# A change to a kernel

A Trainium2 kernel in Tile. Each change is traced through the code before it is run; then its result is given, and at the end why.

## The inputs

From the reference program:

~~~python
D_MODEL = 1024
BATCH = 1
SEQ = 256
DEPTH = 1
MEM_LEN = 256
DA_HEADS = 4
DA_HEAD_DIM = 64
DA_V_DIM = 2 * DA_HEAD_DIM
DA_QK_WIDTH = DA_HEADS * 2 * DA_HEAD_DIM
DA_WIDTH = DA_HEADS * DA_V_DIM
RW_HEADS = 4
RW_HEAD_DIM = 64
RW_WIDTH = RW_HEADS * RW_HEAD_DIM
RW_DECAY_LORA = 64
RW_AAA_LORA = 64
RW_GATE_LORA = 128
RW_COLS = 3 * RW_WIDTH + RW_DECAY_LORA + RW_AAA_LORA + RW_GATE_LORA
MEM_HEADS = 4
MEM_HEAD_DIM = 64
MEM_WIDTH = MEM_HEADS * MEM_HEAD_DIM
D_MIX = DA_WIDTH + RW_WIDTH + MEM_WIDTH
D_IN = 2 * DA_QK_WIDTH + DA_WIDTH + RW_COLS + MEM_WIDTH
Q_BLOCK = 128
N_GROUPS = 4
EXPERTS_PER_GROUP = 4
N_EXPERTS = N_GROUPS * EXPERTS_PER_GROUP
TOP_K_IN_GROUP = 2
D_EXPERT = 512
RMS_EPS = 1e-6
RW_GN_EPS = 64e-5
MASK_VALUE = -1e30
DEPTH_2 = 2
HEAD_DIM = 64
N_HEADS = D_MODEL // HEAD_DIM
A_HEADS = N_HEADS // 2
A_BRANCHES = ((128, 1), (512, 4), (2048, 16))
B_HEADS = N_HEADS - A_HEADS
B_Q_RANK = D_MODEL // 4
IDX_HEADS = 8
IDX_DIM = 32
TOPK_MAX = 256
def setup_inputs(seed=0):
    out = dict(first_inputs(seed))
    for name, value in second_inputs(seed + 1).items():
        if name != "x":
            out[name + "_2"] = value
    return out
def setup_inputs(seed=0):
    import zlib
    import numpy as np
    out = dict(_drawn_inputs(seed))
    spreads = {}
    factors = {'da_lambda_q2': 2.722,
     'da_lambda_k2': 22.514,
     'rw_w2': 22.561,
     'rw_k_k': 23.313,
     'rw_k_a': 3.92,
     'rw_gn_w': 18.435,
     'rw_gn_b': 29.231,
     'mem_norm': 7.357,
     'mem_q_norm': 7.652,
     'mem_k_norm': 8.0,
     'b_group_router': 15.965,
     'b_expert_router': 30.75,
     'final_g_2': 23.823,
     'hyb_cq_g_2': 49.007,
     'swa_sinks_2': 11.321,
     'da_q_norm': 8.0,
     'da_k_norm': 5.717,
     'da_lambda_q1': 46.376,
     'da_lambda_k1': 64.0,
     'da_subln': 6.274,
     'ffn_norm': 6.031,
     'norm_g_2': 2.695,
     'rel_bias_table_2': 3.867}
    for name, (base, spread) in spreads.items():
        noise = np.random.default_rng([zlib.crc32(name.encode()), seed]).standard_normal(out[name].shape)
        drawn = base * np.exp(spread * noise) if base else spread * noise
        out[name] = jnp.asarray(drawn.astype(out[name].dtype))
    for name, factor in factors.items():
        out[name] = (out[name] * factor).astype(out[name].dtype)
    return out
~~~

## The kernel

This version passes the check below. Parts that the changes do not touch are left out, as marked.

~~~python
import itertools
import math
from contextlib import ExitStack, contextmanager
import numpy as np
import concourse.bacc as _bacc
import concourse.bass as bass
import concourse.tile as _tile
from concourse import mybir
from concourse.bass_utils import run_bass_kernel_spmd as _run
F32 = mybir.dt.float32
F32R = mybir.dt.float32r
BF16 = mybir.dt.bfloat16
I32 = mybir.dt.int32
U32 = mybir.dt.uint32
AF = mybir.ActivationFunctionType
OP = mybir.AluOpType
AX = mybir.AxisListType
PSUM = bass.MemoryType.PSUM
DRAM = bass.MemoryType.DRAM
T = 256
D = 1024
# ... lines 22 to 24 left out
class Net:
    def __init__(self, ctx, tc, I):
        self.ctx, self.tc, self.nc, self.I = ctx, tc, tc.nc, I
        nc = self.nc
        self.const = ctx.enter_context(tc.tile_pool(name="const", bufs=1))
        self.wk = ctx.enter_context(tc.tile_pool(name="wk", bufs=2))
        self.dram = ctx.enter_context(tc.tile_pool(name="dram", bufs=1, space=DRAM))
        self.raw0 = ctx.enter_context(tc.tile_pool(name="raw0", bufs=RAW))
        self.ahead, self.lo = [], nc.vector
        self.n = 0
        self.setup()
    def nm(self, s):
        self.n += 1
        return f"{s}_{self.n}"
# ... lines 39 to 45 left out
    def acc(self):
        return self.bank("acc")
    def trp(self):
        return self.bank("tr")
# ... lines 50 to 53 left out
        self.ident = self.const.tile([128, 128], F32, name="ident")
        nc.gpsimd.memset(self.ident, 1.0)
        nc.gpsimd.affine_select(self.ident, self.ident, pattern=[[-1, 128]], compare_op=OP.is_equal,
                                fill=0.0, base=0, channel_multiplier=1)
# ... lines 58 to 61 left out
    def col(self, name, i=0, n=1):
        o = COLS[name][0]
        return self.cols[:, o + i:o + i + n]
    def load(self, src, pieces=1):
        if self.ahead:
            return self.ahead.pop(0)
        r = next(self.ring).tile([128, 4096], F32, name=self.nm("raw"), tag="raw")
# ... lines 69 to 80 left out
    def mm3(self, out, a, b, start, stop):
        mm = self.nc.tensor.matmul
        mm(out, a[0], b[0], start=start, stop=False)
        mm(out, a[0], b[1], start=False, stop=False)
        mm(out, a[1], b[0], start=False, stop=stop)
    def rstd(self, ss, eps, out=None):
        r = self.wk.tile([128, ss.shape[-1]], F32, name=self.nm("rstd"), tag="rstd", bufs=8) if out is None else out
        self.nc.gpsimd.tensor_scalar(r, ss, eps, None, OP.add)
        self.nc.gpsimd.tensor_tensor(r, r, self.mhalf.to_broadcast(list(r.shape)), OP.pow)
        return r
    def prep(self, h, gain, into=None):
        nc = self.nc
        xh, xl = into or (self.wk.tile([128, 8, T], F32R, name=self.nm(n), tag=n, bufs=1) for n in ("xh", "xl"))
        for t in range(2):
            for a in range(2):
                ps = self.trp()
                for i in range(4):
                    k = a * 4 + i
                    nc.tensor.transpose(ps[:, i * 128:(i + 1) * 128], h[t][:, k * 128:(k + 1) * 128], self.ident)
                p3 = ps.rearrange("p (k t) -> p k t", k=4)
                xf = self.wk.tile([128, 4, 128], F32, name=self.nm("xf"), tag="xf")
                g = self.col(gain, a * 4, 4)
                nc.vector.tensor_tensor(xf, p3, g.unsqueeze(2).to_broadcast([128, 4, 128]), OP.mult)
                dh = xh[:, a * 4:a * 4 + 4, t * 128:(t + 1) * 128]
                dl = xl[:, a * 4:a * 4 + 4, t * 128:(t + 1) * 128]
                nc.scalar.copy(dh, xf)
                (nc.vector if a else nc.gpsimd).tensor_tensor(dl, xf, dh.bitcast(F32), OP.subtract)
        rs = []
        for t in range(2):
            sq = self.wk.tile([128, D], BF16, name=self.nm("sq"), tag="sq", bufs=1)
            ss = self.wk.tile([128, 1], F32, name=self.nm("ss"), tag="ss", bufs=4)
            nc.scalar.activation(sq, h[t], AF.Square, scale=1.0 / 32, accum_out=ss)
            rs.append(self.rstd(ss, 1e-6))
        return xh, xl, rs
# ... lines 115 to 134 left out
    def weights(self, extra, nsplit):
        with ExitStack() as st:
            pools = [self.raw0] * RAW
            if extra:
                pools += [st.enter_context(self.tc.tile_pool(name=self.nm("raw"), bufs=extra))] * extra
            if nsplit:
                self.wsp = st.enter_context(self.tc.tile_pool(name=self.nm("wsp"), bufs=nsplit))
            self.ring = itertools.cycle(pools)
            yield
# ... lines 144 to 150 left out
    def ffn(self, h, idx):
        nc = self.nc
        xh, xl, rs = self.prep(h, f"ffn_g{idx}")
# ... lines 154 to 156 left out
        for j in range(6):
# ... lines 158 to 167 left out
            for t in range(2):
# ... lines 169 to 175 left out
                p3 = ps[:, :n].rearrange("p (k t) -> p k t", t=128)
# ... lines 177 to 179 left out
        src = [wsrc[11 + b][:, :(4 if b < 5 else 2) * 1024] for b in range(6)]
        return self.project_back(src, hh, hl, h, range(22), TAILS[idx], scale=0.5)
# ... lines 182 to 185 left out
        ps = self.trp()
# ... lines 187 to 191 left out
    def load_bias(self, h0):
        b = self.ph.tile([128, 4, T], F32, name=self.nm("bias"), tag="bias", bufs=2)
        v = self.bvec
        src = bass.AP(v.tensor, v.offset + h0 * BL, [[1, 128], [BL, 4], [1, T]])
        self.nc.scalar.dma_start(b, src)
        return b
    def row_bc(self, cols):
        nc = self.nc
        ps = self.trp()
        for t in range(2):
            nc.tensor.transpose(ps[:, t * 128:(t + 1) * 128], cols[t].to_broadcast([128, 128]), self.ident)
        bc = self.wk.tile([128, T], F32, name=self.nm("bc"), tag="bc", bufs=2)
# ... lines 204 to 207 left out
        ps = [self.split(w[:, k * n:min(k + kk, nk) * n]) for k in range(0, nk, kk)]
# ... lines 209 to 218 left out
    def projT(self, get, xh, xl, nk=8, c0=0):
        ps = self.acc()
# ... lines 221 to 223 left out
    def projN(self, get, c0, n, xh, xl, first=False):
# ... lines 225 to 230 left out
    def attn_scores(self, qT, kT, biases, sink=None, raw=False):
        nc, wk = self.nc, self.ph
        out, dens = [], []
        for e in range(2):
# ... lines 235 to 239 left out
            nm = wk.tile([128, 2], F32, name=self.nm("nm"), tag="nm", bufs=4)
            den = wk.tile([128, 2], F32, name=self.nm("den"), tag="den", bufs=4)
            for b, sl in ((0, slice(0, 128)), (1, slice(128, 384))):
                nc.vector.tensor_tensor_reduce(s[:, sl], ps[:, sl], biases[e][b], -1.0, 3.0e38, OP.add, OP.min,
                                               nm[:, b:b + 1])
                nc.scalar.activation(s[:, sl], s[:, sl], AF.Exp, bias=nm[:, b:b + 1], scale=-1.0,
                                     accum_out=den[:, b:b + 1])
            if sink is not None:
                es = wk.tile([128, 2], F32, name=self.nm("es"), tag="es", bufs=4)
# ... lines 249 to 257 left out
    def attn_out(self, s2, v, vcol, oh, ol, j):
        nc, wk = self.nc, self.ph
        po = self.acc()
        for e in range(2):
            r = slice(64 * e, 64 * e + 64)
            pt = self.trp()
# ... lines 264 to 279 left out
    def project_back(self, wsrc, xh, xl, h, order, tail, scale=None, tags=("acc",) * 4):
# ... lines 281 to 284 left out
        for b, src in enumerate(wsrc):
# ... lines 286 to 316 left out
    def swa(self, h):
        nc = self.nc
        W = self.I["swa"]
        xh, xl, rs = self.prep(h, "swa_g")
        bc = self.row_bc(rs)
# ... lines 322 to 345 left out
    def hyb(self, h):
        nc, wk = self.nc, self.ph
        W = self.I["hyb"]
# ... lines 349 to 352 left out
        xh, xl, rs = self.prep(h, "hyb_g")
        bc = self.row_bc(rs)
# ... lines 355 to 360 left out
        for t in range(2):
            sq = self.wk.tile([128, D], BF16, name=self.nm("sq"), tag="sq", bufs=1)
            ss = self.wk.tile([128, 1], F32, name=self.nm("ss"), tag="ss", bufs=4)
# ... lines 364 to 370 left out
            p3 = ps[:, :256].rearrange("p (k t) -> p k t", k=2)
            xf = self.wk.tile([128, 4, 128], F32, name=self.nm("xf"), tag="xf")
# ... lines 373 to 392 left out
        for hd in range(8):
# ... lines 394 to 400 left out
            rl = wk.tile([128, 384], F32, name=self.nm("rl"), tag="sc", bufs=4)
# ... lines 402 to 408 left out
        for b, sl, _ in blocks:
# ... lines 410 to 445 left out
    def mixers(self, x):
        nc, wk = self.nc, self.ph
        c1 = wk.tile([128, NC1], F32, name="c1", tag="c1", bufs=1)
        self.c1 = c1
        self.cm = self.const.tile([128, NCM], F32, name="cm")
        xh, xl, rs = self.prep(x, "attn_g")
        bc = self.row_bc(rs)
        W = self.I["win"]
        nc.scalar.dma_start(self.cm, self.I["colsm"])
        rw = self.rwkv_inputs(W, xh, xl, bc)
# ... lines 456 to 502 left out
        for t in range(2):
# ... lines 504 to 507 left out
            p3 = ps[:, :256].rearrange("p (j t) -> p j t", j=2)
            nc.scalar.copy(oh[:, 4:6, ts], p3)
            nc.vector.tensor_sub(ol[:, 4:6, ts], p3, oh[:, 4:6, ts].bitcast(F32))
        W = self.I["wout"]
# ... lines 512 to 515 left out
    def sb(self, shape, tag, bufs=1, cls="a"):
        n = int(np.prod(shape))
        for size, count in CLASSES[cls]:
# ... lines 519 to 544 left out
    def rwkv(self, rw):
        nc = self.nc
        sb = lambda shape, tag, bufs=1: self.sb(shape, tag, cls="r")
        mm, tr = nc.tensor.matmul, nc.tensor.transpose
# ... lines 549 to 560 left out
        for src, bank, rows in ((zp, zp, slice(0, 64)), (ap, ap, slice(64, 128))):
            for hp in range(2):
                mm(bank[:, hp * T:hp * T + T], wa2[rows, hp * 128:hp * 128 + 128], xwa[rows], start=True, stop=True)
        kk, sq = sb([2, T], "kk"), sb([2, T], "kksq")
# ... lines 565 to 602 left out
        for hp in range(2):
            S, A, K = sg[:, hp, :], a[:, hp, :], kk[:, hp, :]
# ... lines 605 to 614 left out
        tiles = lambda z: [z[:, 0, :], z[:, 1, :]]
# ... lines 616 to 623 left out
        N0T, X, XT, N2, N2T, N4 = (sb([8, 64], z) for z in ("N0T", "X", "XT", "N2", "N2T", "N4"))
        hs = [slice(0, 4), slice(4, 8)]
        of = [(par, hp, e, slice(64 * par, 64 * par + 64), slice(64 * e, 64 * e + 64))
              for hp in range(2) for e in range(2) for par in range(2)]
        ck = lambda t, par: slice((2 * t + par) * 64, (2 * t + par) * 64 + 64)
        def against_kr(t, src, dst, banks):
            p3 = [b.rearrange("p (i t) -> p i t", i=4) for b in banks]
# ... lines 631 to 640 left out
        def chunks(t, bank, lhsT, rhs):
            p3 = bank.rearrange("p (i c) -> p i c", c=64)
# ... lines 643 to 651 left out
        for t in range(2):
            s = hs[t]
            p3 = [b[:, :256].rearrange("p (i c) -> p i c", c=64) for b in banks]
# ... lines 655 to 683 left out
        for name, src, dst in (("off16", v, Vn), ("off32", None, KC), ("off64", nbT, NBn)):
            QT = sb([8, 64], "QT")
            G = sb([8, 64], "G")
# ... lines 687 to 711 left out
        for t in range(2):
            p3 = self.rkb().rearrange("p (i c) -> p i c", c=128)
# ... lines 714 to 737 left out
        for c in (1, 2):
            ps = self.rkb()
            nxt = sb([2, 64], "S")
            for e in range(2):
                es = slice(64 * e, 64 * e + 64)
# ... lines 743 to 770 left out
        act.activation(xg, xg, AF.Tanh, scale=0.5)
# ... lines 772 to 775 left out
        g, gw, gc = sb([8, 64], "g"), sb([8, 64], "gw"), sb([8, 64], "gc")
# ... lines 777 to 786 left out
        py, pe = self.rkb(), [self.rkb(), self.rkb()]
        for t in range(2):
            s = hs[t]
            p3 = py[:, t * 256:t * 256 + 256].rearrange("p (i c) -> p i c", c=64)
# ... lines 791 to 816 left out
    def head_norm(self, x, nh, out, eps=1e-6):
        nc = self.nc
        sq = self.sb([512], "hsq", 1)
        n = nh * 64
        nc.scalar.activation(sq[:, :n], x, AF.Square, scale=0.125)
        ss = self.sb([8], "hss", 2)
# ... lines 823 to 838 left out
    def diff_consts(self):
        nc, sb = self.nc, self.sb
        pos = sb([2 + T], "pos").bitcast(I32)
# ... lines 842 to 856 left out
        nc.vector.tensor_tensor(nlam, ls[:, 1:2], ls[:, 0:1], OP.subtract)
        nc.vector.tensor_scalar(nlam, nlam, -(0.8 - 0.6 * math.exp(0.0)), None, OP.add)
        return dist, nlam
    def diff_attn(self, qT, kT, v, dist, nlam, oh, ol):
        nc, sb = self.nc, self.sb
        parts = ((0, slice(0, 128)), (1, slice(128, 384)))
        po = [None, None]
# ... lines 864 to 874 left out
        def second(h, s):
            pt = self.trp()
            for i in range(3):
                nc.tensor.transpose(pt[:, i * 128:(i + 1) * 128], s[:, i * 128:(i + 1) * 128], self.ident)
            pT = sb([384], "pT", 2)
            nc.scalar.copy(pT, pt[:, :384])
            hs = slice(128 * h, 128 * h + 128)
            if h == 0:
                po[:] = [self.acc(), self.acc()]
            nc.tensor.matmul(po[0][:, hs], pT[:, 0:128], v[0][:, hs], start=True, stop=True)
            nc.tensor.matmul(po[1][:, hs], pT[:, 128:256], v[0][:, hs], start=True, stop=False)
            nc.tensor.matmul(po[1][:, hs], pT[:, 256:384], v[1][:, hs], start=False, stop=True)
        self.staggered(4, first, second)
        for t in range(2):
            o = sb([512], "do", 1)
            nc.scalar.copy(o, po[t])
            sq = sb([512], "hsq", 1)
            nc.scalar.activation(sq, o, AF.Square, scale=128.0 ** -0.5)
            ss = sb([8], "hss", 2)
            v4 = lambda z: z.rearrange("p (h c) -> p h c", h=4)
            nc.vector.tensor_reduce(ss[:, :4], v4(sq), AX.X, OP.add)
            self.rstd(ss[:, :4], 1e-6, out=ss[:, :4])
            nc.vector.tensor_tensor(v4(o), v4(o), ss[:, :4].unsqueeze(2).to_broadcast([128, 4, 128]), OP.mult)
            ps = self.trp()
            for h in range(4):
                nc.tensor.transpose(ps[:, h * 128:h * 128 + 128], o[:, h * 128:h * 128 + 128], self.ident)
            xf = self.wk.tile([128, 4, 128], F32, name=self.nm("xf"), tag="xf")
            nc.vector.tensor_scalar(xf, ps.rearrange("p (h t) -> p h t", h=4), self.k1("subln"),
                                    1.0 - (0.8 - 0.6 * math.exp(0.0)), OP.mult, OP.mult)
            ts = slice(t * 128, t * 128 + 128)
            nc.scalar.copy(oh[:, 0:4, ts], xf)
            nc.vector.tensor_sub(ol[:, 0:4, ts], xf, oh[:, 0:4, ts].bitcast(F32))
    def mem_attn(self, qT, kT, mkv, oh, ol):
        nc, sb = self.nc, self.sb
        def first(j):
            out = []
            for e in range(2):
                r = slice(64 * e, 64 * e + 64)
                ps = self.acc()
                s = sb([512], "ms", 4)
                nm, den = sb([2], "nm", 4), sb([2], "den", 4)
                for t in range(2):
                    sl = slice(t * 256, t * 256 + 256)
                    nc.tensor.matmul(ps[:, sl], qT[r, j, t * 128:t * 128 + 128], kT[r, j, :], start=True, stop=True)
                nc.vector.tensor_reduce(nm, ps.rearrange("p (t k) -> p t k", t=2), AX.X, OP.max, negate=True)
                for t in range(2):
                    sl = slice(t * 256, t * 256 + 256)
                    nc.scalar.activation(s[:, sl], ps[:, sl], AF.Exp, bias=nm[:, t:t + 1], accum_out=den[:, t:t + 1])
                nc.vector.reciprocal(den, den)
                for t in range(2):
                    sl = slice(t * 256, t * 256 + 256)
                    nc.vector.tensor_scalar(s[:, sl], s[:, sl], den[:, t:t + 1], None, OP.mult)
                out.append(s)
            return out
        def second(j, s2):
            po = self.acc()
            for e in range(2):
                r = slice(64 * e, 64 * e + 64)
                pt = self.trp()
                for kb in range(2):
                    for t in range(2):
                        nc.tensor.transpose(pt[:, kb * 256 + t * 128:kb * 256 + t * 128 + 128],
                                            s2[e][:, t * 256 + kb * 128:t * 256 + kb * 128 + 128], self.ident)
                pT = sb([512], "mpT", 2)
                nc.scalar.copy(pT, pt)
                c = 256 + 128 * j + 64 * e
                for kb in range(2):
                    nc.tensor.matmul(po[r, :T], mkv[kb][:, c:c + 64], pT[:, kb * 256:kb * 256 + 256],
                                     start=kb == 0, stop=kb == 1)
            nc.scalar.copy(oh[:, 6 + j, :], po[:, :T])
            nc.vector.tensor_sub(ol[:, 6 + j, :], po[:, :T], oh[:, 6 + j, :].bitcast(F32))
# ... lines 946 to 1077 stand in the diff
                for i in range(2):
                    k = 2 * b + i
# ... lines 1080 to 1109 stand in the diff
        def second(p, kept):
            hT, PT, gate = kept
            po = [self.trp(), self.trp()]
            for b in range(2):
                w = self.load(W[6 * p + 4 + b])
                for i in range(2):
                    k = 2 * b + i
                    for a in range(2):
                        for e in range(2):
                            o = (2 * e + i) * 1024 + a * 512
# ... lines 1120 to 1129 stand in the diff
                ys.append((yh, yl))
            for t in range(2):
                for a in range(2):
                    for n in range(2):
# ... lines 1134 to 1164 stand in the diff
                        for b in range(6):
                            wj = p.tile([128, 2048], F32, name=f"ow{e}{b}", tag=f"ow{b}")
                            src = self.I["moe"][bass.ds(pair * 6 + b, 1)].rearrange("a p n -> (a p) n")
                            nc.gpsimd.dma_start(wj, src[:, e * 2048:e * 2048 + 2048])
                            w.append(wj)
# ... lines 1170 to 1182 stand in the diff
                            nc.vector.tensor_tensor(hd, ps[1], s, OP.mult)
                            pt = self.trp()
                            for k in range(4):
                                nc.tensor.transpose(pt[:, k * 128:k * 128 + 128], hd[:, k * 128:k * 128 + 128],
                                                    self.ident)
# ... lines 1188 to 1194 stand in the diff
                                       stop=k == 3)
                                s = slice(a * 512, a * 512 + 512)
                                nc.vector.scalar_tensor_tensor(h[t][:, s], po, gate[:, t, :], h[t][:, s],
                                                               OP.mult, OP.add)
    def final(self, h, fg, out):
        nc = self.nc
        for t in range(2):
            o = self.ph.tile([128, D], F32, name=self.nm("fo"), tag="fo", bufs=1)
            ss = self.wk.tile([128, 2], F32, name=self.nm("fs"), tag="fs", bufs=2)
            sum_ = self.wk.tile([128, 1], F32, name=self.nm("ss"), tag="ss", bufs=4)
            halves = [slice(0, 512), slice(512, 1024)]
            for a, s in enumerate(halves):
                nc.scalar.activation(o[:, s], h[t][:, s], AF.Square, scale=1.0 / 32, accum_out=ss[:, a:a + 1])
            nc.vector.tensor_add(sum_, ss[:, 0:1], ss[:, 1:2])
            r = self.rstd(sum_, 1e-6)
            for a, s in enumerate(halves):
                nc.vector.scalar_tensor_tensor(o[:, s], h[t][:, s], r, fg[:, s], OP.mult, OP.mult)
                (nc.scalar if a else nc.sync).dma_start(out[t * 128:(t + 1) * 128, s], o[:, s])
    def run(self, out):
        nc = self.nc
        h = self.new_h()
        for t in range(2):
            nc.sync.dma_start(h[t], self.I["x"][t * 128:(t + 1) * 128])
# ... lines 1218 to 1227 stand in the diff
                h = self.ffn(h, 0)
            with self.phase():
                h = self.hyb(h)
            for i in (1, 2):
                with self.phase():
                    h = self.ffn(h, i)
            with self.phase():
                h = self.swa(h)
            with self.phase():
                fg = self.ph.tile([128, D], F32, name="fg", bufs=1)
                nc.scalar.dma_start(fg, self.I["final_g"])
# ... lines 1239 to 1250 stand in the diff
NCOL = 0
CLASSES = {"r": ((8, 8), (128, 2), (260, 4), (512, 14), (1024, 5)),
           "a": ((8, 12), (128, 1), (260, 2), (384, 3), (512, 9), (1024, 2))}
BL = 384
def _add(name, n):
    global NCOL
# ... lines 1257 to 1262 left out
for _n in ("attn_g", "mem_g", "moe_g"):
    _add(_n, 8)
# ... lines 1265 to 1268 left out
for _n, _w in (("mu", 8), ("wa0k", 6), ("kk_g", 2), ("rk_g", 2), ("daq_g", 1), ("dak_g", 1), ("subln", 1),
# ... lines 1270 to 1272 left out
    COLS1[_n] = (NC1, _w)
    NC1 += _w
def _blk(w, c0, n):
    k = w.shape[0] // 128
    return w[:, c0:c0 + n].reshape(k, 128, n).transpose(1, 0, 2).reshape(128, k * n)
def _cols(*ws):
    return np.concatenate([_blk(w, c, 128) for w in ws for c in range(0, w.shape[1], 128)], 1)
def pack_ffn(w1, w3, w2):
    out = []
    for j in range(5):
        out.append(_blk(w1, 512 * j, 512))
        out.append(_blk(w3, 512 * j, 512))
    out.append(np.concatenate([_blk(w1, 2560, 256), _blk(w3, 2560, 256)], 1))
    for b in range(5):
        out.append(_blk(w2[512 * b:512 * b + 512], 0, 1024))
    last = _blk(w2[2560:], 0, 1024)
    out.append(np.concatenate([last, np.zeros_like(last)], 1))
    return np.ascontiguousarray(np.stack(out))
def bias_const():
    d = np.arange(BL) - 127
    df = np.maximum(d, 1).astype(np.float32)
    big = 16 + (np.log(df / np.float32(16)) / np.float32(math.log(128.0)) * np.float32(16)).astype(np.int32)
    bucket = np.where(d < 16, np.maximum(d, 0), np.minimum(big, 31))
    onehot = (bucket[None, :] == np.arange(32)[:, None]).astype(np.float32)
    c = (d <= 128).astype(np.int32) + (d % 4 == 0) + (d % 16 == 0)
    ok = d >= 0
    rows = np.empty((32, BL), np.float32)
    rows[:8] = np.where(ok & (c > 0), np.log(np.maximum(c, 1).astype(np.float32)), -1e30)
# ... lines 1301 to 1303 left out
def colvec(v):
    return np.asarray(v).reshape(-1, 128).T
def cols1(X):
    c = np.zeros((128, NC1), np.float32)
    def put(name, arr):
# ... lines 1309 to 1312 left out
        assert arr.shape == (128, n), (name, arr.shape)
# ... lines 1314 to 1328 left out
    p = np.arange(128)[:, None]
    m = np.arange(64)[None]
    q = p % 64
    one = lambda z: z.astype(np.float32)
    put("bsel", one(p // 64 == np.arange(2)[None]))
# ... lines 1334 to 1339 left out
    put("reset", one(np.arange(260) % 65 == 0))
    return c
def pack(X):
    X = {k: np.asarray(v) for k, v in X.items()}
    A = {}
    c = np.zeros((128, NCOL), np.float32)
    def put(name, arr):
        o, n = COLS[name]
        assert arr.shape[1] == n, (name, arr.shape)
        c[:arr.shape[0], o:o + n] = arr
    for i in range(4):
        l, s = divmod(i, 2)
# ... lines 1352 to 1354 left out
    A["bconst"] = np.concatenate([*bias_const(), tab, tab], 1).astype(np.float32)
# ... lines 1356 to 1359 left out
    A["swa"] = np.stack([_cols(b0), _cols(w[:, :512]), _cols(w[:, 512:1024]),
# ... lines 1361 to 1366 left out
    A["hyb"] = np.stack([_blk(va, 0, 512),
# ... lines 1368 to 1376 left out
    put("moe_g", colvec(X["ffn_norm"][0]))
    A["cols1"] = cols1(X)
    w = X["w_in"][0]
    rw = [w[:, 1536 + 128 * i:1664 + 128 * i] for i in RW_ORDER]
    A["win"] = np.stack([_cols(*rw[:4]), _cols(*rw[4:])] + [_blk(w, c, 512) for c in (0, 512, 1024)])
# ... lines 1382 to 1384 left out
    A["wout"] = np.stack([_blk(wo[:512], 0, 1024), _blk(wo[512:], 0, 1024)])
    ps = X["positions"][0]
    lam = np.concatenate([X[f"da_lambda_{n}"][0] for n in ("q1", "k1", "q2", "k2")])
    A["lam"] = np.tile(lam[None], (128, 1))
    A["pos"] = np.concatenate([ps.reshape(2, 128).T, np.tile(ps[None], (128, 1))], 1).astype(np.int32)
    m = np.zeros((128, NCM), np.float32)
# ... lines 1391 to 1400 stand in the diff
    blocks = []
    for p in range(8):
        gu = [np.concatenate([X["w_e_gate"][0, e], X["w_e_up"][0, e]], 1) for e in (2 * p, 2 * p + 1)]
        dn = [X["w_e_down"][0, e] for e in (2 * p, 2 * p + 1)]
        for ws in (gu, dn):
            blocks += [np.concatenate([_blk(w[c:c + 256], 0, 1024) for w in ws], 1)
                       for c in range(0, ws[0].shape[0], 256)]
    A["moe"] = np.stack(blocks)
# ... lines 1409 to 1413 left out
def kernel(**inputs):
    arrays = {k: np.ascontiguousarray(v) for k, v in pack(inputs).items()}
    nc = _bacc.Bacc("TRN2", target_bir_lowering=False, num_devices=1)
    I = {k: nc.dram_tensor(f"in_{k}", list(v.shape), mybir.dt.from_np(v.dtype), kind="ExternalInput").ap()
         for k, v in arrays.items()}
    out = nc.dram_tensor("out", [T, D], F32, kind="ExternalOutput").ap()
# ... lines 1420 to 1422 left out
    return r.results[0]["out"].reshape(1, T, D)
~~~

## The check

Each version is built for the chip and then run in the instruction-level simulator with its race detector on. The run must end, and the outputs must be finite and agree with the reference within bounds. A version can fail by a data race, a semaphore race, a deadlock, NaN or inf, wrong values, a read of memory that it has not written, or a refusal by the build. The simulator fills memory that was never written with NaN and refuses most reads of bytes that still belong to an earlier tile. Tile gives a tile its slot at its first write; tiles of one tag take their slots in the order in which the code first writes them, while other ready work may be reordered; a deadlock over slots is found when the kernel is built.

## Change 1, to the kernel above

~~~diff
--- before.py
+++ after.py
@@ -946,132 +946,125 @@
         self.staggered(2, first, second)
     def moe(self, h):
         nc, wk = self.nc, self.ph
-        mm, tr = nc.tensor.matmul, nc.tensor.transpose
+        mm, tr, tt = nc.tensor.matmul, nc.tensor.transpose, nc.vector.tensor_tensor
         cm = self.cm
         ck = lambda n: cm[:, COLSM[n][0]:COLSM[n][0] + COLSM[n][1]]
-        st = lambda shape, tag: wk.tile([128] + shape, F32, name=self.nm(tag), tag=tag, bufs=1)
-        rh, rl = (wk.tile([128, 512], F32R, name=n, tag="yr", bufs=4)[:, :160].rearrange("p (k n) -> p k n", k=8)
-                  for n in ("rh", "rl"))
-        rw = ck("router").rearrange("p (k n) -> p k n", k=8)
-        nc.scalar.copy(rh, rw)
-        nc.gpsimd.tensor_tensor(rl, rw, rh.bitcast(F32), OP.subtract)
-        xh, xl, rs = self.prep(h, "moe_g")
-        L = st([2, 20], "L")
+        st = lambda shape, tag, dt=F32: wk.tile([128] + shape, dt, name=self.nm(tag), tag=tag, bufs=1)
+        bc = lambda z, *s: z.to_broadcast([128] + list(s))
+        rg = st([8, 20], "rg")
+        nc.gpsimd.tensor_tensor(rg, ck("router").rearrange("p (k n) -> p k n", k=8),
+                                bc(self.col("moe_g", 0, 8).unsqueeze(2), 8, 20), OP.mult)
+        count = st([256], "count", BF16)
+        nc.gpsimd.tensor_copy(count, cm[:, COLSM["tri"][0]:COLSM["tri"][0] + 256])
+        tri, ones = count[:, 0:128], count[:, 128:256]
+        hT = self.wk.tile([128, 8, T], F32, name="hT", tag="xh", bufs=1)
+        L, rs = st([2, 20], "L"), []
+        for t in range(2):
+            for a in range(2):
+                ps = self.trp()
+                for i in range(4):
+                    k = 4 * a + i
+                    tr(ps[:, i * 128:i * 128 + 128], h[t][:, k * 128:k * 128 + 128], self.ident)
+                nc.vector.tensor_copy(hT[:, 4 * a:4 * a + 4, t * 128:t * 128 + 128],
+                                      ps.rearrange("p (k t) -> p k t", k=4))
+            sq = self.wk.tile([128, D], BF16, name=self.nm("sq"), tag="sq", bufs=1)
+            ss = self.wk.tile([128, 1], F32, name=self.nm("ss"), tag="ss", bufs=4)
+            nc.scalar.activation(sq, h[t], AF.Square, scale=1.0 / 32, accum_out=ss)
+            rs.append(self.rstd(ss, 1e-6))
+        ps = [self.acc(), self.acc()]
+        for t in range(2):
+            for k in range(8):
+                mm(ps[t][:, :20], hT[:, k, t * 128:t * 128 + 128], rg[:, k, :], start=k == 0, stop=k == 7)
+            nc.vector.scalar_tensor_tensor(L[:, t, :], ps[t][:, :20], rs[t], ck("rbias"), OP.mult, OP.add)
+        self.moe_rs = rs
+        L4 = L.rearrange("p t (s e) -> p (t s) e", e=4)
+        C, rank = st([10, 4, 2, 4], "C"), st([2, 5, 4], "rank")
+        for i, op in enumerate((OP.is_ge, OP.is_gt)):
+            tt(C[:, :, :, i, :], bc(L4.unsqueeze(2), 10, 4, 4), bc(L4.unsqueeze(3), 10, 4, 4), op)
+        C32 = C.rearrange("p s e i f -> p s (e i f)")
+        tt(C32, C32, bc(ck("ahead").unsqueeze(1), 10, 32), OP.mult)
+        nc.vector.tensor_reduce(rank.rearrange("p t s e -> p (t s e)"), C.rearrange("p s e i f -> p (s e) (i f)"),
+                                AX.X, OP.add)
+        og, Mk = st([2, 4], "og"), st([2, 16], "Mk", BF16)
+        nc.vector.tensor_scalar(og, rank[:, :, 0, :], 0.0, None, OP.is_equal)
+        ogb = bc(og.unsqueeze(3), 2, 4, 4)
+        g4 = lambda z: z.rearrange("p t (g e) -> p t g e", g=4)
+        nc.vector.scalar_tensor_tensor(g4(Mk), rank[:, :, 1:5, :], 2.0, ogb, OP.is_lt, OP.mult)
         ps = self.trp()
-        for k in range(8):
-            self.mm3(ps[:20, :T], (rh[:, k, :], rl[:, k, :]), (xh[:, k, :], xl[:, k, :]), k == 0, k == 7)
-        lt = wk.tile([128, 512], F32, name="lt", tag="es", bufs=1)[:, :T]
-        nc.scalar.copy(lt[:20], ps[:20, :T])
-        ps = self.trp()
-        for t in range(2):
-            tr(ps[:, t * 32:t * 32 + 20], lt[:20, t * 128:(t + 1) * 128], self.ident[:20, :20])
-            nc.vector.scalar_tensor_tensor(L[:, t, :], ps[:, t * 32:t * 32 + 20], rs[t], ck("rbias"), OP.mult, OP.add)
-        nh = [wk.tile([128, D], F32R, name=self.nm("nh"), tag="nh", bufs=2) for _ in range(2)]
-        nl = [wk.tile([128, D], F32R, name=self.nm("nl"), tag="nl", bufs=2) for _ in range(2)]
-        self.moe_rows = (nh, nl)
-        for t in range(2):
+        mm(ps[:, 0:16], tri, Mk[:, 0], start=True, stop=True)
+        mm(ps[:, 16:32], ones, Mk[:, 0], start=True, stop=False)
+        mm(ps[:, 16:32], tri, Mk[:, 1], start=False, stop=True)
+        pos = st([2, 16], "pos")
+        tt(pos, ps[:, 0:32].rearrange("p (t e) -> p t e", t=2), Mk, OP.mult)
+        iota = ck("iota").unsqueeze(1).unsqueeze(1)
+        def places(p):
+            P = wk.tile([128, 2, 128], F32, name=self.nm("P"), tag="P", bufs=2)
+            Pr = wk.tile([128, 2, 128], F32, name=self.nm("Pr"), tag="Pr", bufs=1)
+            tt(P.rearrange("p t (e s) -> p t e s", e=2), bc(pos[:, :, 2 * p:2 * p + 2].unsqueeze(3), 2, 2, 64),
+               bc(iota, 2, 2, 64), OP.is_equal)
+            for t in range(2):
+                nc.vector.tensor_scalar(Pr[:, t, :], P[:, t, :], rs[t], None, OP.mult)
+            return P, Pr
+        def gather(p, Pr):
+            xe = self.wk.tile([128, 2, 8, 128], F32, name=self.nm("xe"), tag="xl", bufs=1)[:, p % 2]
             for a in range(2):
-                s = slice(a * 512, a * 512 + 512)
-                xn = wk.tile([128, 512], F32, name=self.nm("xn"), tag="yf", bufs=2)
-                nc.scalar.activation(xn, h[t][:, s], AF.Copy, scale=rs[t])
-                nc.scalar.copy(nh[t][:, s], xn)
-                nc.gpsimd.tensor_tensor(nl[t][:, s], xn, nh[t][:, s].bitcast(F32), OP.subtract)
-        tt, red = nc.vector.tensor_tensor, nc.vector.tensor_reduce
-        bc = lambda z, *s: z.to_broadcast([128] + list(s))
-        key = ck("key4").unsqueeze(1)
-        def first_max(x, tag):
-            m, eq, km = st([2, 1], tag + "m"), st([2, 4], tag + "e"), st([2, 1], tag + "k")
-            red(m, x, AX.X, OP.max)
-            tt(eq, x, bc(m, 2, 4), OP.is_equal)
-            tt(eq, eq, bc(key, 2, 4), OP.mult)
-            red(km, eq, AX.X, OP.max)
-            o = st([2, 4], tag + "o")
-            tt(o, bc(key, 2, 4), bc(km, 2, 4), OP.is_equal)
-            return o, m
-        gl = L[:, :, 0:4]
-        og, gm = first_max(gl, "g")
-        ge, gs = st([2, 4], "ge"), st([2, 1], "gs")
-        tt(ge, gl, bc(gm, 2, 4), OP.subtract)
-        nc.scalar.activation(ge, ge, AF.Exp)
-        red(gs, ge, AX.X, OP.add)
-        nc.vector.reciprocal(gs, gs)
-        el4, el = st([2, 4, 4], "el4"), st([2, 4], "el")
-        tt(el4, L[:, :, 4:20].rearrange("p t (g e) -> p t g e", g=4), bc(og.unsqueeze(3), 2, 4, 4), OP.mult)
-        red(el, el4.rearrange("p t g e -> p t e g"), AX.X, OP.add)
-        o1, v1 = first_max(el, "a")
-        el2 = st([2, 4], "el2")
-        nc.vector.scalar_tensor_tensor(el2, o1, -3.0e38, el, OP.mult, OP.add)
-        o2, v2 = first_max(el2, "b")
-        gm4 = st([2, 4], "gm4")
-        tt(gm4, o1, o2, OP.add)
-        G, Mk = st([2, 4, 4], "G"), st([2, 4, 4], "Mk")
-        ogb = bc(og.unsqueeze(3), 2, 4, 4)
-        tt(Mk, bc(gm4.unsqueeze(2), 2, 4, 4), ogb, OP.mult)
-        M2, G2 = Mk.rearrange("p t g e -> p t (g e)"), G.rearrange("p t g e -> p t (g e)")
-        ps = self.trp()
-        mm(ps[:, 0:16], ck("tri"), M2[:, 0], start=True, stop=True)
-        mm(ps[:, 16:32], ck("ones"), M2[:, 0], start=True, stop=False)
-        mm(ps[:, 16:32], ck("tri"), M2[:, 1], start=False, stop=True)
-        pos = st([2, 16], "pos")
-        p3 = ps[:, 0:32].rearrange("p (t e) -> p t e", t=2)
-        nc.vector.scalar_tensor_tensor(pos, p3, 1.0, M2, OP.add, OP.mult)
-        nc.vector.tensor_scalar(pos, pos, -1.0, None, OP.add)
-        iota = ck("iota").unsqueeze(1)
-        def places(q):
-            P = wk.tile([128, 2, 256], F32R, name=self.nm("P"), tag="P", bufs=2)
-            for t in range(2):
-                tt(P[:, t, :].rearrange("p (e s) -> p e s", e=4), bc(pos[:, t, 4 * q:4 * q + 4].unsqueeze(2), 4, 64),
-                   bc(iota, 4, 64), OP.is_equal)
-            return P
-        def gather(q, P):
-            xe = self.wk.tile([128, 8, 256], F32, name=self.nm("xe"), tag="xh" if q % 2 == 0 else "xl", bufs=1)
-            for k in range(0, 8, 2):
                 ps = self.trp()
-                for i in range(2):
+                for i in range(4):
+                    k = 4 * a + i
                     for t in range(2):
-                        for n, src in enumerate((nh, nl)):
-                            mm(ps[:, i * 256:i * 256 + 256], src[t][:, (k + i) * 128:(k + i) * 128 + 128], P[:, t, :],
-                               start=t == 0 and n == 0, stop=t == 1 and n == 1)
-                if k % 4:
-                    for i in range(2):
-                        nc.scalar.activation(xe[:, k + i, :], ps[:, i * 256:i * 256 + 256], AF.Copy,
-                                             scale=self.col("moe_g", k + i))
-                else:
-                    nc.vector.tensor_tensor(xe[:, k:k + 2, :], ps.rearrange("p (k s) -> p k s", k=2),
-                                            bc(self.col("moe_g", k, 2).unsqueeze(2), 2, 256), OP.mult)
+                        mm(ps[:, i * 128:i * 128 + 128], h[t][:, k * 128:k * 128 + 128], Pr[:, t, :], start=t == 0,
+                           stop=t == 1)
+                for i in range(0, 4, 2):
+                    k = 4 * a + i
+                    p3 = ps[:, i * 128:i * 128 + 256].rearrange("p (k s) -> p k s", k=2)
+                    if i:
+                        for j in range(2):
+                            nc.scalar.activation(xe[:, k + j, :], p3[:, j, :], AF.Copy, scale=self.col("moe_g", k + j))
+                    else:
+                        tt(xe[:, k:k + 2, :], p3, bc(self.col("moe_g", k, 2).unsqueeze(2), 2, 128), OP.mult)
             return xe
         Ps, xes = {0: places(0)}, {}
-        xes[0] = gather(0, Ps[0])
-        ex, w1 = st([2, 1], "ex"), st([2, 1], "w1")
-        tt(ex, v2, v1, OP.subtract)
-        nc.scalar.activation(ex, ex, AF.Exp)
-        nc.vector.tensor_scalar(w1, ex, 1.0, None, OP.add)
+        xes[0] = gather(0, Ps[0][1])
+        el4, el, o12, gx = st([2, 4, 4], "el4"), st([2, 2], "el"), st([2, 2, 4, 4], "o12"), st([2, 4], "gx")
+        for i in range(2):
+            o = o12[:, i]
+            nc.vector.scalar_tensor_tensor(o, rank[:, :, 1:5, :], float(i), ogb, OP.is_equal, OP.mult)
+            tt(el4, g4(L[:, :, 4:20]), o, OP.mult)
+            nc.vector.tensor_reduce(el[:, :, i:i + 1], el4.rearrange("p t g e -> p t (g e)"), AX.X, OP.add)
+        gl, gs, w1, w2 = L[:, :, 0:4], st([2, 1], "gs"), st([2, 1], "w1"), st([2, 1], "w2")
+        nc.vector.tensor_reduce(gs, gl, AX.X, OP.max)
+        tt(gx, gl, bc(gs, 2, 4), OP.subtract)
+        nc.scalar.activation(gx, gx, AF.Exp)
+        nc.vector.tensor_reduce(gs, gx, AX.X, OP.add)
+        nc.vector.reciprocal(gs, gs)
+        tt(w2, el[:, :, 1:2], el[:, :, 0:1], OP.subtract)
+        nc.scalar.activation(w2, w2, AF.Exp)
+        nc.vector.tensor_scalar(w1, w2, 1.0, None, OP.add)
         nc.vector.reciprocal(w1, w1)
         tt(w1, w1, gs, OP.mult)
-        tt(ex, ex, w1, OP.mult)
-        gw = st([2, 4], "gw")
-        tt(gw, o1, bc(w1, 2, 4), OP.mult)
-        tt(o2, o2, bc(ex, 2, 4), OP.mult)
-        tt(gw, gw, o2, OP.add)
-        tt(G, bc(gw.unsqueeze(2), 2, 4, 4), ogb, OP.mult)
-        over = wk.tile([128, 2, 16], F32, name="over", tag="over", bufs=1)
-        nc.vector.scalar_tensor_tensor(over, pos, float(SLOTS), G2, OP.is_ge, OP.mult)
-        big = st([2], "big")
-        nc.vector.tensor_reduce(big[:, 0:1], pos.rearrange("p t e -> p (t e)"), AX.X, OP.max)
+        tt(w2, w2, w1, OP.mult)
+        G2, G = st([2, 16], "G"), st([2, 16], "Gb")
+        f2 = lambda i: o12[:, i].rearrange("p t g e -> p t (g e)")
+        tt(G2, f2(0), bc(w1, 2, 16), OP.mult)
+        tt(G, f2(1), bc(w2, 2, 16), OP.mult)
+        tt(G2, G2, G, OP.add)
+        over = st([2, 16], "over")
+        nc.vector.scalar_tensor_tensor(over, pos, float(SLOTS), G2, OP.is_gt, OP.mult)
+        big = st([1], "big")
+        nc.vector.tensor_reduce(big, pos.rearrange("p t e -> p (t e)"), AX.X, OP.max)
         tb = self.trp()
-        tr(tb[:1, :128], big[:, 0:1], self.ident)
-        flag = wk.tile([1, 2], I32, name="flag", tag="flag", bufs=1)
-        fm = st([2], "fm")
-        nc.vector.tensor_reduce(fm[:1, 0:1], tb[:1, :128], AX.X, OP.max)
-        nc.vector.tensor_copy(flag[:1, 0:1], fm[:1, 0:1])
+        tr(tb[:1, :128], big, self.ident)
+        flag = wk.tile([1, 1], I32, name="flag", tag="flag", bufs=1)
+        fm = st([1], "fm")
+        nc.vector.tensor_reduce(fm[:1], tb[:1, :128], AX.X, OP.max)
+        nc.vector.tensor_copy(flag, fm[:1])
         self.flag, self.over = flag, over
         W = self.I["moe"]
         y = [[self.acc(), self.acc()] for _ in range(2)]
         def first(p):
-            q, j = divmod(p, 2)
-            if j == 0 and q < 3:
-                Ps[q + 1] = places(q + 1)
-            xe, P = xes[q], Ps[q]
+            if p < 7:
+                Ps[p + 1] = places(p + 1)
+            xe, P = xes[p], Ps[p][0]
             ps = [self.acc(), self.acc()]
             for b in range(4):
                 w = self.load(W[6 * p + b])
@@ -1080,30 +1073,27 @@
                     for c in range(2):
                         for e in range(2):
                             o = (2 * e + i) * 1024 + c * 512
-                            s = j * 128 + e * 64
-                            mm(ps[c][e * 64:e * 64 + 64, :], xe[:, k, s:s + 64], w[:, o:o + 512], start=k == 0,
-                               stop=k == 7)
-            if j == 0 and q < 3:
-                xes[q + 1] = gather(q + 1, Ps[q + 1])
-            js = slice(j * 128, j * 128 + 128)
+                            mm(ps[c][e * 64:e * 64 + 64, :], xe[:, k, e * 64:e * 64 + 64], w[:, o:o + 512],
+                               start=k == 0, stop=k == 7)
+            if p < 7:
+                xes[p + 1] = gather(p + 1, Ps[p + 1][1])
             pt = self.trp()
             for t in range(2):
-                tr(pt[:, t * 128:t * 128 + 128], P[:, t, js].bitcast(F32), self.ident)
+                tr(pt[:, t * 128:t * 128 + 128], P[:, t, :], self.ident)
             for t in range(2):
-                mm(pt[:, T:T + 2], P[:, t, js].bitcast(F32), G2[:, t, 2 * p:2 * p + 2], start=t == 0, stop=t == 1)
-            PT = wk.tile([128, T], F32R, name=self.nm("PT"), tag="PT", bufs=2)
+                mm(pt[:, T:T + 2], P[:, t, :], G2[:, t, 2 * p:2 * p + 2], start=t == 0, stop=t == 1)
+            PT = self.wk.tile([128, T], F32R, name=self.nm("PT"), tag="bc", bufs=2)
             nc.scalar.copy(PT, pt[:, :T])
             gate = wk.tile([128, 1], F32, name=self.nm("gate"), tag="gate", bufs=2)
             for e in range(2):
                 r = slice(64 * e, 64 * e + 64)
                 nc.vector.tensor_copy(gate[r], pt[r, T + e:T + e + 1])
-            s = wk.tile([128, 512], F32, name=self.nm("es"), tag="es", bufs=1)
+            s = self.wk.tile([128, 512], F32, name=self.nm("es"), tag="sq", bufs=1)
             nc.scalar.activation(s, ps[0], AF.Silu)
-            hd = wk.tile([128, 512], F32, name=self.nm("eh"), tag="eh", bufs=1)
-            tt(hd, ps[1], s, OP.mult)
+            tt(s, ps[1], s, OP.mult)
             pt = self.trp()
             for i in range(4):
-                tr(pt[:, i * 128:i * 128 + 128], hd[:, i * 128:i * 128 + 128], self.ident)
+                tr(pt[:, i * 128:i * 128 + 128], s[:, i * 128:i * 128 + 128], self.ident)
             hT = wk.tile([128, 512], F32, name=self.nm("eT"), tag="eT", bufs=2)
             nc.scalar.copy(hT, pt)
             return hT, PT, gate
@@ -1120,10 +1110,10 @@
                             mm(po[a][e * 64:e * 64 + 64, :], hT[:, k * 128 + e * 64:k * 128 + e * 64 + 64],
                                w[:, o:o + 512], start=k == 0, stop=k == 3)
             ys = []
+            yr = self.wk.tile([128, 4, 512], F32R, name=self.nm("yr"), tag="xh", bufs=1)
             for a in range(2):
-                yf = wk.tile([128, 512], F32, name=self.nm("yf"), tag="yf", bufs=2)
-                yh = wk.tile([128, 512], F32R, name=self.nm("yh"), tag="yr", bufs=4)
-                yl = wk.tile([128, 512], F32R, name=self.nm("yl"), tag="yr", bufs=4)
+                yf = self.wk.tile([128, 512], F32, name=self.nm("yf"), tag="xf")
+                yh, yl = yr[:, 2 * a], yr[:, 2 * a + 1]
                 nc.vector.tensor_scalar(yf, po[a], gate, None, OP.mult)
                 nc.scalar.copy(yh, yf)
                 nc.vector.tensor_sub(yl, yf, yh.bitcast(F32))
@@ -1134,31 +1124,33 @@
                         mm(y[t][a], PT[:, t * 128:t * 128 + 128], ys[a][n], start=p == 0 and n == 0,
                            stop=p == 7 and n == 1)
         self.staggered(8, first, second)
+        return y
+    def add(self, h, y):
         for t in range(2):
             for a in range(2):
                 s = slice(a * 512, (a + 1) * 512)
-                tt(h[t][:, s], y[t][a], h[t][:, s], OP.add)
-        return h
+                self.nc.vector.tensor_add(h[t][:, s], y[t][a], h[t][:, s])
     def moe_overflow(self, h):
         nc, tc = self.nc, self.tc
-        nh, nl = self.moe_rows
+        rs = self.moe_rs
         mm = nc.tensor.matmul
-        n = nc.values_load(self.flag[0:1, 0:1], min_val=-1, max_val=255)
-        with tc.If(n >= SLOTS):
+        n = nc.values_load(self.flag[0:1, 0:1], min_val=0, max_val=256)
+        with tc.If(n > SLOTS):
             with tc.tile_pool(name="over", bufs=1) as p:
-                xT = p.tile([128, 2, 2, D], F32, name="oxT")
-                for n, src in enumerate((nh, nl)):
-                    for t in range(2):
-                        for a in range(2):
-                            ps = self.trp()
-                            for i in range(4):
-                                nc.tensor.transpose(ps[:, i * 128:i * 128 + 128],
-                                                    src[t][:, (4 * a + i) * 128:(4 * a + i) * 128 + 128].bitcast(F32),
-                                                    self.ident)
-                            nc.vector.tensor_tensor(
-                                xT[:, n, t, a * 512:a * 512 + 512].rearrange("p (k t) -> p k t", k=4),
-                                ps.rearrange("p (k t) -> p k t", k=4),
-                                self.col("moe_g", 4 * a, 4).unsqueeze(2).to_broadcast([128, 4, 128]), OP.mult)
+                xT = p.tile([128, 2, D], F32, name="oxT")
+                for t in range(2):
+                    hn = p.tile([128, D], F32, name=f"ohn{t}", tag="ohn")
+                    nc.vector.tensor_scalar(hn, h[t], rs[t], None, OP.mult)
+                    for a in range(2):
+                        ps = self.trp()
+                        for i in range(4):
+                            k = 4 * a + i
+                            nc.tensor.transpose(ps[:, i * 128:i * 128 + 128], hn[:, k * 128:k * 128 + 128], self.ident)
+                        nc.vector.tensor_tensor(
+                            xT[:, t, a * 512:a * 512 + 512].rearrange("p (k t) -> p k t", k=4),
+                            ps.rearrange("p (k t) -> p k t", k=4),
+                            self.col("moe_g", 4 * a, 4).unsqueeze(2).to_broadcast([128, 4, 128]), OP.mult)
+                ps = [self.acc(), self.acc()]
                 with tc.For_i(0, 8) as pair:
                     for e in range(2):
                         w = []
@@ -1170,13 +1162,11 @@
                         gate = p.tile([128, 2, 1], F32, name=f"og{e}", tag="og")
                         nc.vector.tensor_copy(gate, self.over[:, :, bass.ds(pair * 2 + e, 1)])
                         for t in range(2):
-                            ps = [self.acc(), self.acc()]
                             for c in range(2):
                                 for k in range(8):
                                     o = (k % 2) * 1024 + c * 512
-                                    for n in range(2):
-                                        mm(ps[c], xT[:, n, t, k * 128:k * 128 + 128], w[k // 2][:, o:o + 512],
-                                           start=k == 0 and n == 0, stop=k == 7 and n == 1)
+                                    mm(ps[c], xT[:, t, k * 128:k * 128 + 128], w[k // 2][:, o:o + 512],
+                                       start=k == 0, stop=k == 7)
                             s = p.tile([128, 512], F32, name=f"os{e}{t}", tag="os")
                             hd = p.tile([128, 512], F32, name=f"oh{e}{t}", tag="oh")
                             nc.scalar.activation(s, ps[0], AF.Silu)
@@ -1188,7 +1178,7 @@
                             hT = p.tile([128, 512], F32, name=f"oT{e}{t}", tag="oT")
                             nc.vector.tensor_copy(hT, pt)
                             for a in range(2):
-                                po = self.acc()
+                                po = ps[a]
                                 for k in range(4):
                                     o = (k % 2) * 1024 + a * 512
                                     mm(po, hT[:, k * 128:k * 128 + 128], w[4 + k // 2][:, o:o + 512], start=k == 0,
@@ -1218,10 +1208,11 @@
         with self.banks(**BANKS1), self.weights(0, 3), self.phase():
             h = self.mixers(h)
         with self.banks(acc=6, tr=2), self.phase():
-            with self.weights(5, 0):
-                h = self.moe(h)
+            with self.weights(MOE_RAW, 0):
+                y = self.moe(h)
             ahead = [self.load(self.I["ffn0"][0])]
             self.moe_overflow(h)
+            self.add(h, y)
         self.ahead = ahead
         with self.banks(acc=6, tr=2), self.weights(1, 5):
             with self.phase():
@@ -1239,12 +1230,13 @@
                 h = self.ffn(h, 3)
                 self.final(h, fg, out)
 SLOTS = 64
+MOE_RAW = 5
 PLAN = "EPqCQkKmnvMNDoda"
 TAILS = {0: 2, 1: 2, 2: 2, 3: 5, "swa": 2, "hyb": 2, "mix": 4}
 RW_ORDER = (6, 2, 3, 0, 1, 4, 5, 7)
 COLSM = {}
 NCM = 0
-for _n, _w in (("router", 160), ("rbias", 20), ("key4", 4), ("iota", 64), ("tri", 128), ("ones", 128)):
+for _n, _w in (("router", 160), ("rbias", 20), ("ahead", 32), ("iota", 64), ("tri", 128), ("ones", 128)):
     COLSM[_n] = (NCM, _w)
     NCM += _w
 COLS = {}
@@ -1391,10 +1383,12 @@
     rw = np.concatenate([X["w_group_router"][0], X["w_expert_router"][0]], 1)
     rb = np.concatenate([X["b_group_router"][0], X["b_expert_router"][0]])
     p = np.arange(128)
+    e = np.arange(4)
+    ahead = np.stack([e[None] < e[:, None], e[None] > e[:, None]], 1).astype(np.float32)
     for name, arr in (("router", _blk(rw, 0, 20)), ("rbias", np.tile(rb[None], (128, 1))),
-                      ("key4", np.tile(np.float32([[4, 3, 2, 1]]), (128, 1))),
-                      ("iota", np.tile(np.arange(64, dtype=np.float32)[None], (128, 1))),
-                      ("tri", (p[:, None] < p[None]).astype(np.float32)), ("ones", np.ones((128, 128), np.float32))):
+                      ("ahead", np.tile(ahead.reshape(1, 32), (128, 1))),
+                      ("iota", np.tile(np.arange(1, 65, dtype=np.float32)[None], (128, 1))),
+                      ("tri", (p[:, None] <= p[None]).astype(np.float32)), ("ones", np.ones((128, 128), np.float32))):
         o, n = COLSM[name]
         m[:, o:o + n] = arr
     A["colsm"] = m
~~~

### Trace

1. Hunks in order.
 - `moe`, head: `prep`, the split router and the rows `nh`/`nl` go. In come `rg`, `count` (BF16), `hT` (tag `xh`), logits in two `acc` banks, `C`, `rank`, `og`, `Mk` (BF16), and `pos` counted from 1.
 - `places`/`gather`: pairs replace quads; `P` (two buffers), `Pr` (one), `xe` in tag `xl`.
 - Gates, `over` and `flag` are recomputed from `rank` and `pos`.
 - `first`: `PT` moves to tag `bc`, `s` to tag `sq`, `hd` is dropped. `second`: `yr` goes to tag `xh`, `yf` to tag `xf`.
 - The tail returns `y`; `add` runs after `moe_overflow`.
 - Overflow: `xT` halves, `ohn` is new, `ps` is hoisted and reused as `po`.
 - Constants: `ahead` replaces `key4`, `iota` is 1..64, `tri` includes the diagonal.

2. Are the new constants found where they are read? Widths 160, 20, 32, 64, 128, 128 put `tri` at 276 and `ones` at 404, so `COLSM["tri"][0]+256` spans both. `count[:, 0:128]` and `[128:256]` split them correctly. NCM goes from 504 to 532, which is 112 bytes more.

3. Router. `hT[:, k, t*128:...]` is [128 d, 128 tokens] and `rg[:, k, :]` is [128 d, 20]; the output is `ps[t][:, :20]`, with one bank per t and start at k=0. `hT` has all 8 k and both t written by the four `tensor_copy` calls before the products. The gain is inside `rg`, and `rs[t]` scales rows before `rbias` is added. The algebra equals the old normalised product, now in F32.

4. Ranking. `L4` is [128,10,4]: t step 20 equals 5 times 4, so `(t s)` merges. For `C[s,e,i,f]`, input 0 varies with f and input 1 with e: i=0 is L[f] >= L[e], i=1 is L[f] > L[e]. `ahead[e,0,f]` is f<e and `ahead[e,1,f]` is f>e. With a tie between 1 and 2, entry 2 counts 1 and entry 1 does not count 2, so the lower index wins, as the descending key 4,3,2,1 did. The reduction maps 40 rows of 8 to 40 ranks. Every row of `C` is written by the two `tt` calls.

5. Are the operand patterns too deep? The `tensor_tensor` patterns have at most three free dims, and the Trainium skill's page on DVE scalar operands names that layout as three 3-D patterns. For `scalar_tensor_tensor` the Trainium skill does not say. `g4(Mk)` is contiguous; `rank[:, :, 1:5, :]` collapses to (t step 20, 16); `ogb` collapses to (8, broadcast 4). Each is at most two dims after merging, no deeper than stepped operands need. No printed line shows a limit being crossed.

6. Positions. `Mk` is 0 or 1, exact in BF16. For t=0, `tri` with p<=j gives an inclusive count; for t=1, `ones` on `Mk[:,0]` plus `tri` on `Mk[:,1]`. Multiplying by `Mk` gives 0 for an unselected token and 1..256 otherwise. `iota` 1..64 matches slots and 0 matches none. Position 64 takes the last slot; 65 goes to `over` through `is_gt` and raises `n > SLOTS`. The bound `max_val=256` covers the largest count. The three small groups share a bank, but each uses separate columns and closes before the next starts.

7. Gates. The selected group is the maximum, so 1/sum(exp(gl-max)) is its probability. `o12[:, 0]` and `[:, 1]` hold ranks 0 and 1 within it; `w2` becomes exp(second-first), `w1` becomes gs/(1+w2), and then `w2*w1`. `G2` is the sum of both terms, finished before `first` reads it.

8. `gather`: does reuse of `xl` with one buffer block? p=0: `xe0` is written once the preceding `xl` tile is released. `first(0)` reads `xe0` in all 32 products (4 blocks, 2 i, 2 c, 2 e); only then does the code call `gather(1)`. `xe1` waits on those PE reads, which nothing later feeds. p=3 is alike; p=7 gathers nothing. The half `p % 2` is written over all 8 k, and only that half is read. `Pr(p+1)` is written in `first(p)` after `gather(p)` has read `Pr(p)` in the previous trip. `P(p+1)` replaces `P(p-1)`, whose last reads are in `first(p-1)`.

9. Shared tags. `yr` takes 4·512·4 = 8192 bytes, the size of `hT` (8·256·4); `hT` is finished at the logits. `yr(p)` follows the last `y` product reading `yr(p-1)`. `s` takes 2048 bytes, matching `sq` at 1024 BF16, and is last read by the four transposes. `PT` keeps two buffers, as in its old tag. The body of `staggered` is left out; the old `PT` and the current `eT` carry the same two-buffer lifetime. SBUF loses `nh`/`nl` (16 KiB), `yr`, `yf`, `es`, `eh` and the old `PT`, against small additions.

10. PSUM: do six `acc` banks suffice now that `y` lives through overflow? `y` holds four from `second(0)` on; `first` uses the other two. In overflow, `ps` takes exactly these two, and `po = ps[a]` asks for no more. At a=0, bank 0 is rewritten only after Silu read it, because `hT` depends on `hd`, which depends on `s`. Bank 1 was read by `hd`. The next t waits on the accumulate into `h[t]`. These are tile dependencies that Tile orders; total six, no seventh request.

11. Are two groups open in one bank harmful? In `ps[c]`, e=0 writes partitions 0-63 and e=1 writes 64-127. The Trainium skill's PSUM page keeps written bits per bank and quadrant, so one start leaves the other group alone. In `gather` each 128-column group finishes its two products before the next starts.

12. Overflow data. `hn` reads `h[t]` before the loop and before `add`, so h is still the unmixed input. `moe_rs` lives in `rstd` with eight buffers, with no `rstd` call in between. `ohn` has one buffer; t=1 waits for t=0's transposes, which do not need t=1. `xT` is filled for both t and both a.

13. Engines: `rg` and `count` on gpsimd touch SBUF only. `add` has one PSUM input. `h`, `Pr`, `xe` and the weights are F32 pairs; `PT` with `yr` is an F32R pair, and `count` with `Mk` is BF16. No mixed product is printed.

14. Weighing: no fault was followed to failure. The riskiest new access is the six-bank use in overflow with `y` held, closed by `po = ps[a]`; next is `xe` in one `xl` buffer, closed by calling `gather` after the product loop. A residual doubt is builder limits on the deeper `scalar_tensor_tensor` patterns. The forecast is that the version passes.

Verdict before the run: it passes the check (chance of passing: 82 in 100).

### Result

The version passed the check.

## Why change 1 passed

A near version deadlocked:

~~~text
DeadlockException: Deadlock detected!
Tile raw_703_3855 (needed by I-3856, InstDMACopy from kernel.py::71) is waiting for a slot of tag 'raw' of pool 'raw0' (bufs=3); all of that tag's slots are held by raw_618_3307, raw_675_3697, raw_692_3787.
Tile acc_623_3382 (needed by I-3323, BassTileConditionalBlock from kernel.py::1138) is waiting for a slot of tag 'acc' of pool 'pp_385' (bufs=6); only 4 of that tag's slots are held (by acc_427_2284, acc_428_2285, acc_429_2286, acc_430_2287), but this control-flow block can't start until as many are free as its body uses.
If the tiles on a line above must be live at the same time, raise bufs= for their tag or give some of them another tag.
[cut]
~~~

From that version to this one:

~~~diff
--- before.py
+++ after.py
@@ -1151,4 +1151,5 @@
                             ps.rearrange("p (k t) -> p k t", k=4),
                             self.col("moe_g", 4 * a, 4).unsqueeze(2).to_broadcast([128, 4, 128]), OP.mult)
+                ps = [self.acc(), self.acc()]
                 with tc.For_i(0, 8) as pair:
                     for e in range(2):
@@ -1162,5 +1163,4 @@
                         nc.vector.tensor_copy(gate, self.over[:, :, bass.ds(pair * 2 + e, 1)])
                         for t in range(2):
-                            ps = [self.acc(), self.acc()]
                             for c in range(2):
                                 for k in range(8):
@@ -1179,5 +1179,5 @@
                             nc.vector.tensor_copy(hT, pt)
                             for a in range(2):
-                                po = self.trp()
+                                po = ps[a]
                                 for k in range(4):
                                     o = (k % 2) * 1024 + a * 512
~~~

The riskiest place is PSUM in the overflow block. `self.add(h, y)` now runs after `self.moe_overflow(h)`, so the four banks of `y` stay held while `tc.If(n > SLOTS)` runs. The phase has `acc=6`, leaving two free.

The passing code writes `ps = [self.acc(), self.acc()]` once, before `tc.For_i(0, 8)`, and reuses that pair for both e, both t and, through `po = ps[a]`, the down product. The block therefore asks for two `acc` tiles, and two are free.

The near version called the same pair inside `for t in range(2)`: 2 e × 2 t × 2 = 8 `acc` tiles in the body, at most two needed at once by the data flow. Its message names the conditional block, the four held tiles (likely `y`), and the deciding rule: the block "can't start until as many are free as its body uses". The message does not print how many it counts, but two free were not enough. The `raw` wait on its first line is likely a consequence further down.

Before change 1 the overflow body also took fresh `acc` banks, but `y` had already been added into `h`, so those four could be free. Reuse stays ordered because `hT` depends on the reads of both banks, and Tile tracks this.

On a chip. No chip run of this version is shown, and a pass in the simulator leaves that open.

The trace in hindsight. Step 10 decided it: four banks of `y` plus one pair is six.

Step 14's "closed by `po = ps[a]`" is false as the closing line: the near version took `po` from `trp`, adding no `acc` request, and still deadlocked. The line that closes it is the pair hoisted out of the loops. Step 10 did not reach the rule that a control-flow block needs free slots for its body.

Step 6's "three small groups" with "separate columns" is also false: there are two groups, columns 0:16 and 16:32, the second holding two products.

The pass settles step 5's doubt about builder limits on the `scalar_tensor_tensor` patterns. Step 9 rested partly on `staggered`, whose body is left out.

To carry over. When a change keeps PSUM tiles live across a Tile conditional block, count the slots of that tag the whole block's body uses (its tiles, up to the tag's `bufs`) against those left free, and not only the number its data flow needs at one moment.
